# A change to a kernel

A Trainium2 kernel in Tile for eight cores. Each change is traced through the code before it is run; then its result is given, and at the end why.

## The inputs

From the reference program:

~~~python
D_MODEL = 1024
BATCH = 1
SEQ = 256
DEPTH = 1
HG_HEADS = 4
HG_DK = 128
HG_DV = 128
HG_KEY_WIDTH = HG_HEADS * HG_DK
HG_WIDTH = HG_HEADS * HG_DV
HG_CHUNK = 64
MB_HEADS = 8
MB_DH = 64
MB_WIDTH = MB_HEADS * MB_DH
MB_BLOCK = 256
MB_TOPK = 3
MB_QCHUNK = 16
REL_BUCKETS = 32
REL_MAX_DIST = 128
N_GROUPS = 4
EXPERTS_PER_GROUP = 8
N_EXPERTS = N_GROUPS * EXPERTS_PER_GROUP
TOP_K = 2
EXPERT_HIDDEN = 512
MOE_BLOCK = 128
DN_ALPHA = (2.0 * DEPTH) ** 0.25
DN_BETA = (8.0 * DEPTH) ** -0.25
NORM_EPS = 1e-5
IN_SIZES = (HG_KEY_WIDTH, HG_KEY_WIDTH, HG_WIDTH, HG_WIDTH, MB_WIDTH, MB_WIDTH, MB_WIDTH, D_MODEL, D_MODEL)
IN_COLS = sum(IN_SIZES)
kernel_name = 'hybrid_hgrn2_moba_hmoe_block'
_drawn_inputs = setup_float32
def setup_float32(seed: int = 0) -> dict:
    key = jax.random.key(0)
    ks = jax.random.split(key, 20)
    f32 = jnp.float32
    L = DEPTH
    def normal(k, shape, std):
        return jax.random.normal(k, shape, f32) * std
    col_scale = jnp.concatenate([jnp.full((n,), s, f32) for n, s in
                                 zip(IN_SIZES, (1.0, 1.0, DN_BETA, 1.0, 1.0, 1.0, DN_BETA, 1.0, 1.0))])
    return {
        'x': normal(ks[0], (BATCH, SEQ, D_MODEL), 1.0),
        'w_in': normal(ks[1], (L, D_MODEL, IN_COLS), D_MODEL ** -0.5) * col_scale,
        'b_in': normal(ks[2], (L, IN_COLS), 0.02),
        'lb_logits': normal(ks[3], (L + 1, HG_KEY_WIDTH), 0.5),
        'hg_norm_g': 1.0 + normal(ks[4], (L, HG_WIDTH), 0.1),
        'rel_bias': normal(ks[5], (REL_BUCKETS, MB_HEADS), 0.5),
        'w_proj_a': normal(ks[6], (L, HG_WIDTH, D_MODEL), DN_BETA * HG_WIDTH ** -0.5),
        'w_proj_b': normal(ks[7], (L, MB_WIDTH, D_MODEL), DN_BETA * MB_WIDTH ** -0.5),
        'w_out': normal(ks[8], (L, D_MODEL, D_MODEL), DN_BETA * D_MODEL ** -0.5),
        'ln1_g': 1.0 + normal(ks[9], (L, D_MODEL), 0.1),
        'ln1_b': normal(ks[10], (L, D_MODEL), 0.02),
        'w_group': normal(ks[11], (L, D_MODEL, N_GROUPS), D_MODEL ** -0.5),
        'b_group': normal(ks[12], (L, N_GROUPS), 0.01),
        'w_expert': normal(ks[13], (L, D_MODEL, N_EXPERTS), D_MODEL ** -0.5),
        'b_expert': normal(ks[14], (L, N_EXPERTS), 0.01),
        'w_gate_up': normal(ks[15], (L, N_EXPERTS, D_MODEL, 2 * EXPERT_HIDDEN), D_MODEL ** -0.5),
        'w_down': normal(ks[16], (L, N_EXPERTS, EXPERT_HIDDEN, D_MODEL), DN_BETA * EXPERT_HIDDEN ** -0.5),
        'ln2_g': 1.0 + normal(ks[17], (L, D_MODEL), 0.1),
        'ln2_b': normal(ks[18], (L, D_MODEL), 0.02),
    }
def setup_float32(seed=0):
    import zlib
    import numpy as np
    out = dict(_drawn_inputs(seed))
    spreads = {}
    factors = {'b_in': 4.448,
     'lb_logits': 6.653,
     'hg_norm_g': 3.82,
     'rel_bias': 4.593,
     'b_group': 15.424,
     'b_expert': 22.48,
     'ln2_b': 2.925}
    for name, (base, spread) in spreads.items():
        noise = np.random.default_rng([zlib.crc32(name.encode()), seed]).standard_normal(out[name].shape)
        drawn = base * np.exp(spread * noise) if base else spread * noise
        out[name] = __import__('jax').numpy.asarray(drawn.astype(out[name].dtype))
    for name, factor in factors.items():
        out[name] = (out[name] * factor).astype(out[name].dtype)
    return out
def setup_inputs():
    return {k: jnp.asarray(v).astype(jnp.bfloat16) for k, v in setup_float32(0).items()}
~~~

## The kernel

This version passes the check below.

~~~python
import contextlib
import math
import ml_dtypes
import numpy as np
import concourse.bass as bass
from concourse import mybir
from concourse.libnrt import PhysicalAddress, dma_engine_bitmask_d2d, get_dma_mask_from_physical, logical_to_physical_core_id
BF = mybir.dt.bfloat16
F32 = mybir.dt.float32
ALU = mybir.AluOpType
ACTF = mybir.ActivationFunctionType
AX = mybir.AxisListType
ALPHA = 2.0 ** 0.25
EPS = 1e-5
LEVELS = (64, 32, 16, 8, 4, 2, 1)
CAP = 64
DEPTH = 6
N0, N1, N2, N3 = 10, 8, 5, 3
N4 = 53 - N0 - N1 - N2 - N3
GROUPS = [list(range(8))]
def input_shard_spec():
    A = ("core_a", "core_b", "hbm")
    return {
        "w_gate_up": (None, A, None, None),
        "w_down": (None, A, None, None),
        "w_out": (None, A[:2], None),
        "w_proj_a": (None, None, A[:2]),
        "w_proj_b": (None, None, A[:2]),
    }
def _bucket(d):
    if d < 16:
        return d
    v = np.float32(np.log(np.float32(d) / np.float32(16))) / np.float32(math.log(128 / 16)) * np.float32(16)
    return min(16 + int(np.float32(v)), 31)
def _tables():
    cols, off = [], {}
    def put(name, arr):
        off[name] = sum(c.shape[1] for c in cols)
        cols.append(arr.reshape(128, -1).astype(np.float32))
    oh = np.zeros((128, 384))
    for i in range(384):
        if i >= 128:
            oh[_bucket(i - 128), i] = 1
        else:
            oh[32, i] = -1e30
    put("oh", oh[:, ::-1])
    rw = np.zeros((128, 128))
    for m in range(128):
        rw[m // 16, m] = 1
    put("rows", rw)
    return np.concatenate(cols, 1).astype(ml_dtypes.bfloat16), off
def kernel(tc, ins, outs):
    nc = tc.nc
    out = outs[0]
    V, S, G, T, Q = nc.vector, nc.scalar, nc.gpsimd, nc.tensor, nc.sync
    tab, off = _tables()
    NT = tab.shape[1]
    tab_d = nc.inline_tensor(tab, name="k_tab")
    SYNC = mybir.DependencyInfo(mybir.DependencyClass.Sync, mybir.DependencyReason.DATA)
    def dep(a, b, why):
        tc.add_manual_dep(a.ins, b.ins.name, SYNC, reason=why)
    with (
        tc.tile_pool(name="w", bufs=1) as wp,
        tc.tile_pool(name="s", bufs=1) as sp,
        tc.tile_pool(name="ps", bufs=8, space=bass.MemoryType.PSUM) as pp,
        tc.tile_pool(name="dr", bufs=1, space=bass.MemoryType.DRAM) as dp,
    ):
        def sb(name, shape, dt=F32, tag=None):
            return sp.tile(shape, dt, name=name, tag=tag or name)
        def psf(name):
            return pp.tile([128, 512], F32, name=name, tag="ps")
        def psb(name):
            return pp.tile([128, 1024], BF, name=name, tag="ps")
        with contextlib.ExitStack() as ctx:
            hm = sb("hm", [128, 1024], BF)
            p1r = sb("p1r", [128, 2, 1024], BF)
            x1n = sb("x1n", [128, 8, 256], BF)
            cA = sb("cA", [128, 2, 32])
            cM = sb("cM", [128, 2, 32], BF)
            p2r = sb("p2r", [128, 2, 1024], BF)
            x2n = sb("x2n", [128, 8, 256], BF)
            recvs = [hm, p1r, x1n, cM, cA, p2r, x2n]
            ctx.enter_context(tc.manual_schedule())
            cc = ctx.enter_context(tc.collective(replica_groups=GROUPS, shared_outs=[r[:] for r in recvs], sems=14))
            se = cc.sems
            def xchg(k, dst, src, **kw):
                inc = cc.remote_dma_broadcast_einops(dst, src, remote_sem=se[k], **kw)
                cc.wait_inc(se[k], inc, acquire=[dst])
            x = sb("x", [128, 2, 1024], BF)
            cst = sb("cst", [128, NT], BF)
            wi = wp.tile([128, 8, 960], BF, name="wi")
            bi = sb("bi", [1, 960], BF)
            ones = sb("ones", [128, 512], BF)
            xsrc = ins["x"][0].rearrange("(a p) d -> p a d", p=128)
            win = ins["w_in"][0]
            loads = []
            def paced(o, i, lag=3, **kw):
                c = Q.dma_start(out=o, in_=i, **kw)
                if len(loads) >= lag:
                    dep(c, loads[-lag], "keep the queues short")
                loads.append(c)
            def load_t(eng, name, w):
                eng.dma_start(out=cst[:, off[name] : off[name] + w], in_=tab_d[:, off[name] : off[name] + w])
            wgu = wp.tile([128, 4, 8, 1024], BF, name="wgu")
            rows = wgu[0:1, 3].rearrange("o k n -> o (k n)")
            lbr, ngr_, bir = rows[:, 0:1024], rows[:, 1024:1536], rows[:, 1536:7168]
            rbf = sb("rbf", [33, 8], BF)
            G.memset(rbf[:], 1.0)
            Q.dma_start(out=x[:, 0], in_=xsrc[:, 0])
            S.dma_start(out=x[:, 1], in_=xsrc[:, 1])
            pq = nc.sync.partition_id()
            pt = nc.tensor.partition_id()
            S.dma_start(out=lbr.rearrange("o (s n) -> o s n", s=2), in_=ins["lb_logits"][:, :].unsqueeze(0))
            S.dma_start(out=rbf[0:32, :], in_=ins["rel_bias"][:, :])
            S.dma_start(out=cst[0:33, off["oh"] : off["oh"] + 512], in_=tab_d[0:33, off["oh"] : off["oh"] + 512])
            S.dma_start(out=ngr_, in_=ins["hg_norm_g"][0:1, :])
            S.preload_act_table_set("natural_log_exp_and_others")
            tms = sb("tms", [128, 128])
            G.iota(tms[:], pattern=[[1, 128]], base=0, channel_multiplier=-1, allow_small_or_imprecise_dtypes=True)
            V.memset(ones[:], 1.0)
            ident = sb("ident", [128, 128], BF)
            V.tensor_scalar(ident[:], tms[:], 0.0, None, ALU.is_equal)
            ident = ident[:]
            mown = sb("mown", [128, 8, 128], BF)
            V.tensor_scalar(mown[:, 7], tms[:], 0.0, None, ALU.is_ge)
            for l, h in enumerate(LEVELS):
                c_ = mown[:, 7].rearrange("p (n w) -> p n w", w=2 * h)
                V.tensor_tensor(out=mown[:, l].rearrange("p (n w) -> p n w", w=2 * h), in0=c_, in1=c_[:, :, h - 1 : h].broadcast_to([128, 64 // h, 2 * h]), op=ALU.not_equal)
            pv = nc.vector.partition_id()
            hv = pv // 2
            mprev = sb("mprev", [128, 128], BF)
            ltri = sb("ltri", [128, 128], BF)
            V.tensor_scalar(mprev[:], tms[:], 0.0, None, ALU.is_lt)
            V.tensor_scalar(ltri[:], tms[:], 0.0, None, ALU.is_gt)
            head = pq // 2
            segs, pos = {}, 0
            for name, base, n in (
                ("i", 1024 + head * 128, 128), ("f", 512 + head * 128, 128), ("g", 1536 + head * 128, 128),
                ("q", head * 128, 128), ("v", 3072 + pq * 64, 64), ("mq", 2048 + pq * 64, 64),
                ("mk", 2560 + pq * 64, 64),
                ("gt", 3584 + pq % 2 * 1024 + head * 256, 256),
            ):
                segs[name] = (pos, n, base)
                pos += n
            boff = {"q": 0, "f": 128, "i": 256, "g": 384, "mq": 512, "mk": 576, "v": 640, "gt": 704}
            def load_w(name, lag=3):
                p0, n, base = segs[name]
                paced(wi[:, :, p0 : p0 + n], win[:, bass.ds(base, n)].rearrange("(k p) n -> p k n", p=128), lag)
            load_w("f")
            load_w("q")
            Asb = sb("Asb", [128, 128], BF)
            G.memset(Asb[:], 0.0)
            nhalf = sb("nhalf", [128, 1])
            G.memset(nhalf[:], -0.5)
            epsr = sb("epsr", [128, 2])
            G.memset(epsr[:, 0:1], 0.0)
            G.memset(epsr[:, 1:2], EPS)
            par = sb("par", [128, 2])
            G.iota(par[:], pattern=[[1, 2]], base=0, channel_multiplier=0, allow_small_or_imprecise_dtypes=True)
            onef = sb("onef", [1, 128])
            G.memset(onef[:], 1.0)
            lnr = sb("lnr", [8, 4, 256], BF)
            G.dma_start(out=bir, in_=ins["b_in"][0:1, :])
            for n, nm_ in enumerate(("ln1_g", "ln1_b", "ln2_g", "ln2_b")):
                ap0 = ins[nm_][0:1, :]
                G.dma_start(out=lnr[:, n, :], in_=bass.AP(ap0.tensor, ap0.offset, [[0, 2], [256, 4], [1, 256]]))
            wr = sb("wr", [128, 8, 36], BF)
            wrg = sb("wrg", [128, 8, 4], BF)
            wre = sb("wre", [128, 8, 32], BF)
            G.dma_start(out=wrg[:], in_=ins["w_group"][0].rearrange("(p k) e -> p k e", k=8))
            G.dma_start(out=wre[:], in_=ins["w_expert"][0].rearrange("(p k) e -> p k e", k=8))
            br = sb("br", [1, 36], BF)
            G.dma_start(out=br[:, 0:4], in_=ins["b_group"][0:1, :])
            G.dma_start(out=br[:, 4:36], in_=ins["b_expert"][0:1, :])
            t33 = sb("t33", [128, 33])
            for b in range(4):
                G.iota(t33[32 * b : 32 * b + 32], pattern=[[1, 33]], base=-1, channel_multiplier=-1, allow_small_or_imprecise_dtypes=True)
            mask = sb("mask", [128, 6, 32], BF)
            G.memset(mask[:], 0.0)
            G.tensor_scalar(mask[:, 5], t33[:, 1:33], 0.0, None, ALU.is_equal)
            G.tensor_scalar(t33[:], t33[:], 0.0, None, ALU.is_ge)
            for l, h in enumerate(LEVELS[2:]):
                n = 16 // h
                mid, lo_ = (t33[:, c : c + 2 * h * (n - 1) + 1 : 2 * h].unsqueeze(2).broadcast_to([128, n, h]) for c in (h, 0))
                G.tensor_tensor(out=mask[:, l].rearrange("p (n w) -> p n w", w=2 * h)[:, :, h : 2 * h], in0=mid, in1=lo_, op=ALU.subtract)
            load_w("mq")
            load_w("mk")
            load_w("i", 4)
            load_w("v")
            load_w("g")
            load_w("gt")
            wpt = wp.tile([128, 2, 1024], BF, name="wpt")
            wo = wp.tile([128, 2, 1024], BF, name="wo")
            paced(wpt[:, 0].rearrange("p (h n) -> p h n", h=4), ins["w_proj_a"][0].rearrange("(h p) n -> p h n", p=128), cond=1 - pq % 2)
            paced(wpt[:, 1].rearrange("p (h n) -> p h n", h=4), ins["w_proj_b"][0].rearrange("(h p) n -> p h n", p=128), 4, cond=pq % 2)
            paced(wo[:], ins["w_out"][0].rearrange("(m p) n -> p m n", p=128), 5)
            wd = wp.tile([128, 4, 4, 1024], BF, name="wd")
            chunks, parts = [], []
            def part_gu(e):
                gu = ins["w_gate_up"][0, e].rearrange("(k p) n -> p k n", p=128)
                for c in range(8):
                    parts.append((wgu[:, e, c], gu[:, c]))
            def part_dn(e, k, n_):
                parts.append((wd[:, e, k, n_], ins["w_down"][0, e].rearrange("(k p) n -> p k n", p=128)[:, k, n_]))
            for e in range(4):
                part_gu(e)
                for c in range(4 if e < 2 else 0):
                    part_dn(e, c, slice(0, 1024))
            for k in range(2):
                for e in (2, 3):
                    part_dn(e, slice(2 * k, 2 * k + 2), slice(0, 512))
            for c in (512, 768):
                part_dn(2, slice(0, 4), slice(c, c + 256))
                for k in ((0, 4),) if c == 512 else ((0, 2), (2, 3), (3, 4)):
                    part_dn(3, slice(*k), slice(c, c + 256))
            for i in (23, 16, 9):
                parts[i : i + 1] = [tuple(t[:, h : h + 512] for t in parts[i]) for h in (0, 512)]
            def stream(n, after=None):
                for i in range(n):
                    o, s_ = parts[len(chunks)]
                    c = Q.dma_start(out=o, in_=s_)
                    if i == 0 and after is not None:
                        dep(c, after, "leave the queues to the exchange")
                    prev = (loads + chunks)[-DEPTH]
                    dep(c, prev, "pace the weight stream")
                    chunks.append(c)
            stream(N0)
            jf = sb("jf", [128, 1])
            al_h = float(np.float32(ml_dtypes.bfloat16(ALPHA)))
            def warm(n):
                pw = psf("pwm")
                for _ in range(n):
                    T.matmul(pw[:], lhsT=ones[:, 0:128], rhs=ones[:], start=True, stop=True)
            warm(4)
            xT = sb("xT", [128, 8, 256], BF)
            def x_t(a):
                for kh in range(2):
                    pt_ = psb("xtp")
                    for k in range(4):
                        kk_ = 4 * kh + k
                        T.transpose(pt_[:, k * 128 : (k + 1) * 128], x[:, a, kk_ * 128 : (kk_ + 1) * 128], ident)
                    eng = V.tensor_copy if kh == 0 else S.copy
                    eng(xT[:, 4 * kh : 4 * kh + 4, a * 128 : (a + 1) * 128], pt_[:, 0:512].rearrange("p (k t) -> p k t", k=4))
            x_t(0)
            lbd = sb("lbd1", [1, 2, 128])
            l0 = lbr[:, bass.ds(hv * 128, 128)]
            l1 = lbr[:, bass.ds(hv * 128 + 512, 128)]
            V.tensor_tensor(out=lbd[:, 0], in0=l1, in1=l0, op=ALU.subtract)
            V.tensor_tensor(out=lbd[:, 1], in0=l0, in1=l1, op=ALU.subtract)
            V.tensor_scalar(lbd[:], lbd[:], 40.0, None, ALU.min)
            rbt = sb("rbt", [33, 1], BF)
            V.tensor_copy(rbt[:], rbf[:, bass.ds(pv, 1)])
            x_t(1)
            xO = sb("xO", [128, 8, 128], BF)
            V.tensor_copy(xO[:], xT[:, :, bass.ds((pv % 2) * 128, 128)])
            for b0, r0, n_, w_, d_ in ((0, 0, 4, 128, hv * 128), (512, 2048, 3, 64, pv * 64), (704, 3584, 1, 256, pv % 2 * 1024 + hv * 256)):
                src_ = bir[:, r0 : r0 + n_ * (512 if r0 < 3584 else 2048)].rearrange("o (s n) -> o s n", s=n_)
                V.tensor_copy(bi[0:1, b0 : b0 + n_ * w_].rearrange("o (s n) -> o s n", s=n_), src_[:, :, bass.ds(d_, w_)])
            V.tensor_copy(jf[:], par[:, bass.ds(pv % 2, 1)])
            ngr = sb("ngr", [1, 128], BF)
            V.tensor_copy(ngr[:], ngr_[:, bass.ds(hv * 128, 128)])
            def proj_tok(o, lhs, name):
                p0, n, _ = segs[name]
                for k in range(8):
                    T.matmul(o, lhsT=lhs[:, k], rhs=wi[:, k, p0 : p0 + n], start=(k == 0), stop=False)
                T.matmul(o, lhsT=ones[0:1, 0:128], rhs=bi[0:1, boff[name] : boff[name] + n], start=False, stop=True)
            def proj_col(o, rhs, name, ntok, m=0):
                p0, n, _ = segs[name]
                p0, n, b0 = p0 + 128 * m, min(n, 128), boff[name] + 128 * m
                for k in range(8):
                    T.matmul(o, lhsT=wi[:, k, p0 : p0 + n], rhs=rhs[:, k], start=(k == 0), stop=False)
                T.matmul(o, lhsT=bi[0:1, b0 : b0 + n], rhs=ones[0:1, 0:ntok], start=False, stop=True)
            x0 = xT[:, :, 0:128]
            x1_ = xT[:, :, 128:256]
            def b2(ap, n):
                return ap.unsqueeze(1).broadcast_to([ap.shape[0], n, ap.shape[1]])
            def fl(ap):
                return ap.rearrange("p a b -> p (a b)")
            BIGE = float(2.0**62)
            S.activation(lbd[:], lbd[:], ACTF.Exp)
            S.activation(lbd[:], lbd[:], ACTF.Ln, bias=1.0)
            S.activation(lbd[:], lbd[:], ACTF.Exp, scale=-1.0)
            warm(1)
            pf = psf("pf")
            proj_tok(pf[:, 128:256], x0, "f")
            proj_tok(pf[:, 0:128], xO, "f")
            ef = sb("ef", [128, 2, 128])
            S.activation(fl(ef[:]), pf[:, 0:256], ACTF.Exp, scale=-1.0)
            V.tensor_scalar(ef[:], ef[:], BIGE, None, ALU.min)
            plb = psf("plb")
            T.matmul(plb[:, 0:256], lhsT=onef[:], rhs=fl(lbd[:]), start=True, stop=True)
            lb_ = plb[:, 0:128]
            oml = sb("oml", [128, 128])
            S.copy(oml[:], plb[:, 128:256])
            ohp = psf("ohp")
            o_ = off["oh"]
            T.matmul(ohp[:, 0:384], lhsT=rbt[:].broadcast_to([33, 128]), rhs=cst[0:33, o_ : o_ + 384], start=True, stop=True)
            png = psf("png")
            T.matmul(png[:, 0:128], lhsT=ones[0:1, 0:128], rhs=ngr[:], start=True, stop=True)
            L1 = sb("L1", [128, 2, 128])
            L2 = sb("L2", [128, 2, 128])
            tl = sb("tl", [128, 2, 128])
            V.tensor_tensor(out=tl[:], in0=ef[:], in1=b2(lb_, 2), op=ALU.mult)
            S.activation(L1[:], ef[:], ACTF.Ln, bias=1.0)
            S.activation(L2[:], tl[:], ACTF.Ln, bias=1.0)
            wrow = sb("wrow", [128, 384], BF)
            V.tensor_copy(wrow[:], ohp[:, 0:384])
            tb = sb("tb", [128, 256], BF)
            w0 = wrow[0:1, :]
            G.dma_start(out=tb[:], in_=bass.AP(w0.tensor, w0.offset + 127, [[384, 1], [-1, 128], [1, 256]]))
            pqt = psf("pqt")
            proj_col(pqt[:, 0:128], xO, "q", 128)
            lf = sb("lf", [128, 2, 128])
            lhi = sb("lhi", [128, 2, 128], BF)
            llo = sb("llo", [128, 2, 128], BF)
            V.tensor_tensor(out=lf[:], in0=L2[:], in1=L1[:], op=ALU.subtract)
            V.tensor_copy(lhi[:], lf[:])
            V.tensor_tensor(out=llo[:], in0=lf[:], in1=lhi[:], op=ALU.subtract)
            rf = sb("rf", [128, 2, 128])
            S.activation(rf[:], L1[:], ACTF.Exp, scale=-1.0)
            G.tensor_tensor(out=ef[:], in0=ef[:], in1=b2(oml[:], 2), op=ALU.mult)
            e16 = sb("e16", [128, 16])
            V.tensor_reduce(out=e16[:], in_=ident.rearrange("p (u w) -> p w u", w=16), axis=AX.X, op=ALU.add)
            sel = sb("sel", [128, 2, 32], BF)
            G.memset(sel[:], 0.0)
            selx = sb("selx", [128, 2, 2, 32], BF)
            G.memset(selx[:], 0.0)
            seltok = sb("seltok", [128, 128])
            G.memset(seltok[:], 0.0)
            G.tensor_copy(sel[:].rearrange("p q (u w) -> p (q u) w", w=16)[:, 0::3], e16[:].unsqueeze(1).broadcast_to([128, 2, 16]))
            for b in (0, 64):
                G.tensor_scalar(seltok[b : b + 64, b : b + 64].rearrange("p (u w) -> p u w", w=16), e16[b : b + 64].unsqueeze(1).broadcast_to([64, 4, 16]), 1.0 / 1024, None, ALU.mult)
            G.tensor_copy(wr[:, :, 0:4], wrg[:])
            G.tensor_copy(wr[:, :, 4:36], wre[:])
            iota = sb("iota", [128, CAP])
            G.iota(iota[:], pattern=[[1, CAP]], base=-1000, channel_multiplier=0, allow_small_or_imprecise_dtypes=True)
            eq = sb("eq", [128, 128])
            S.activation(eq[:], pqt[:, 0:128], ACTF.Exp, scale=-1.0)
            V.tensor_scalar(eq[:], eq[:], BIGE, None, ALU.min)
            S.activation(eq[:], eq[:], ACTF.Ln, bias=1.0)
            S.activation(eq[:], eq[:], ACTF.Exp, scale=-1.0)
            kb = sb("kb", [128, 2, 128], BF)
            V.tensor_tensor(out=kb[:], in0=ef[:], in1=rf[:], op=ALU.mult)
            qT = sb("qT", [128, 128], BF)
            V.tensor_tensor(out=qT[:], in0=pqt[:, 0:128], in1=eq[:], op=ALU.mult)
            pm = psf("pm")
            proj_col(pm[0:64, 0:256], xT, "mq", 256)
            E = sb("E", [128, 9, 128], BF)
            QE = sb("QE", [128, 8, 128], BF)
            KE = sb("KE", [128, 7, 128], BF)
            for hlf in (1, 0):
                pe = psf("pe")
                for src, st in ((lhi, True), (llo, False)):
                    T.matmul(pe[:], lhsT=src[:, 0], rhs=fl(mown[:, 4 * hlf : 4 * hlf + 4]), start=st, stop=not st)
                S.activation(fl(E[:, 4 * hlf : 4 * hlf + 4]), pe[:], ACTF.Exp)
                if hlf:
                    pk = psb("pk")
                    for a in range(2):
                        T.transpose(pk[:, a * 128 : (a + 1) * 128], kb[:, a], ident)
                    kT = sb("kT", [128, 2, 128], BF)
                    V.tensor_copy(fl(kT[:]), pk[:, 0:256])
            pe = psf("pe")
            for src, st in ((lhi, True), (llo, False)):
                T.matmul(pe[:, 0:128], lhsT=src[:, 1], rhs=mprev[:], start=st, stop=not st)
            S.activation(E[:, 8], pe[:, 0:128], ACTF.Exp)
            proj_col(pm[0:64, 256:512], xT, "mk", 256)
            V.tensor_tensor(out=QE[:, 4:8], in0=E[:, 4:8], in1=b2(qT[:], 4), op=ALU.mult)
            V.tensor_tensor(out=KE[:, 4:7], in0=E[:, 4:7], in1=b2(kT[:, 0], 3), op=ALU.mult)
            V.tensor_tensor(out=QE[:, 0:4], in0=E[:, 0:4], in1=b2(qT[:], 4), op=ALU.mult)
            V.tensor_tensor(out=KE[:, 0:4], in0=E[:, 0:4], in1=b2(kT[:, 0], 4), op=ALU.mult)
            KP = sb("KP", [128, 128], BF)
            V.tensor_tensor(out=KP[:], in0=E[:, 8], in1=kT[:, 1], op=ALU.mult)
            mq = sb("mq", [64, 256], BF)
            mk = sb("mk", [64, 256], BF)
            S.mul(mq[:], pm[0:64, 0:256], 0.125)
            S.copy(mk[:], pm[0:64, 256:512])
            pS = psf("pS")
            for b in range(4):
                sl = slice(32 * b, 32 * b + 32)
                for l in range(6):
                    kl = KE[:, 2 + l, sl] if l < 5 else kT[:, 0, sl]
                    ql = QE[:, 2 + l, sl] if l < 5 else qT[:, sl]
                    T.matmul(pS[sl, l * 32 : l * 32 + 32], lhsT=kl, rhs=ql, start=True, stop=True, tile_position=(0, 32 * b))
            pA = psf("pA")
            T.matmul(pA[:, 0:128], lhsT=KP[:], rhs=QE[:, 7], start=True, stop=True)
            T.matmul(pA[0:64, 192:256], lhsT=KE[:, 0, 0:64], rhs=QE[:, 0, 64:128], start=True, stop=True)
            T.matmul(pA[0:32, 160:192], lhsT=KE[:, 1, 0:32], rhs=QE[:, 1, 32:64], start=True, stop=True)
            T.matmul(pA[64:96, 224:256], lhsT=KE[:, 1, 64:96], rhs=QE[:, 1, 96:128], start=True, stop=True)
            pz = psf("pz")
            T.matmul(pz[:, 0:128], lhsT=mq[:, 0:128], rhs=mk[:, 0:128], start=True, stop=False)
            T.matmul(pz[:, 0:128], lhsT=ident, rhs=tb[:, 128:256], start=False, stop=True)
            T.matmul(pz[:, 128:384], lhsT=mq[:, 128:256], rhs=mk[:], start=True, stop=False)
            T.matmul(pz[:, 128:384], lhsT=ident, rhs=tb[:], start=False, stop=True)
            pi = psf("pi")
            proj_tok(pi[:, 0:128], xO, "i")
            proj_tok(pi[:, 128:256], x0, "i")
            Sm = sb("Sm", [128, 6, 32])
            V.tensor_tensor(out=fl(Sm[:]), in0=pS[:, 0:192], in1=fl(mask[:]), op=ALU.mult)
            AsT = sb("AsT", [128, 32], BF)
            with nc.allow_low_precision("one nonzero term per sum"):
                V.tensor_reduce(out=AsT[:], in_=Sm[:].rearrange("p a b -> p b a"), axis=AX.X, op=ALU.add)
            nm = sb("nm", [128, 2])
            V.tensor_reduce(out=nm[:, 0:1], in_=pz[:, 0:128], axis=AX.X, op=ALU.max, negate=True)
            V.tensor_reduce(out=nm[:, 1:2], in_=pz[:, 128:384], axis=AX.X, op=ALU.max, negate=True)
            APv = sb("APv", [128, 128], BF)
            S.mul(APv[:], pA[:, 0:128], jf[:])
            S.copy(Asb[0:64, 64:128], pA[0:64, 192:256])
            S.copy(Asb[0:32, 32:64], pA[0:32, 160:192])
            S.copy(Asb[64:96, 96:128], pA[64:96, 224:256])
            for b in range(4):
                sl = slice(32 * b, 32 * b + 32)
                S.copy(Asb[sl, sl], AsT[sl])
            pb = sb("pb", [128, 384], BF)
            rsum = sb("rsum", [128, 2])
            S.activation(pb[:, 0:128], pz[:, 0:128], ACTF.Exp, bias=nm[:, 0:1], accum_out=rsum[:, 0:1])
            S.activation(pb[:, 128:384], pz[:, 128:384], ACTF.Exp, bias=nm[:, 1:2], accum_out=rsum[:, 1:2])
            rr = sb("rr", [128, 2])
            V.reciprocal(rr[:], rsum[:])
            V.tensor_scalar(pb[:, 0:128], pb[:, 0:128], rr[:, 0:1], None, ALU.mult)
            V.tensor_scalar(pb[:, 128:384], pb[:, 128:384], rr[:, 1:2], None, ALU.mult)
            rs_ = sb("rs_", [128, 1])
            vi = sb("vi", [128, 2, 128], BF)
            S.copy(fl(vi[:]), pi[:, 0:256])
            pv_ = psf("pv")
            proj_tok(pv_[:, 0:64], x0, "v")
            proj_tok(pv_[:, 64:128], x1_, "v")
            pg = psf("pg")
            proj_tok(pg[:, 0:128], xO, "g")
            eg = sb("eg", [128, 128])
            S.activation(eg[:], pg[:, 0:128], ACTF.Exp, scale=-1.0)
            po = psf("po")
            T.matmul(po[:, 0:128], lhsT=APv[:], rhs=vi[:, 1], start=True, stop=False)
            T.matmul(po[:, 0:128], lhsT=Asb[:], rhs=vi[:, 0], start=False, stop=True)
            junk = sb("junk", [128, 128])
            ss = sb("ss", [128, 1])
            S.activation(junk[:], po[:, 0:128], ACTF.Square, accum_out=ss[:])
            V.tensor_scalar(eg[:], eg[:], BIGE, None, ALU.min)
            S.activation(eg[:], eg[:], ACTF.Ln, bias=1.0)
            S.activation(eg[:], eg[:], ACTF.Exp, scale=-1.0)
            V.tensor_scalar(ss[:], ss[:], 128 * EPS, None, ALU.add)
            G.tensor_tensor(out=rs_[:], in0=ss[:], in1=nhalf[:], op=ALU.pow)
            mv = sb("mv", [128, 2, 64], BF)
            V.tensor_copy(mv[:].rearrange("t a d -> t (a d)"), pv_[:, 0:128])
            gg = sb("gg", [128, 128])
            V.tensor_tensor(out=gg[:], in0=pg[:, 0:128], in1=eg[:], op=ALU.mult)
            V.scalar_tensor_tensor(out=gg[:], in0=gg[:], scalar=128**0.5, in1=png[:, 0:128], op0=ALU.mult, op1=ALU.mult)
            on = sb("on", [128, 128], BF)
            V.scalar_tensor_tensor(out=on[:], in0=po[:, 0:128], scalar=rs_[:], in1=gg[:], op0=ALU.mult, op1=ALU.mult)
            def tanh_half(o, i):
                S.activation(o, i, ACTF.Tanh, scale=0.5)
            sg = sb("sg", [128, 2, 256])
            def gate(m):
                pgt = psf("pgt")
                proj_col(pgt[:, 0:256], xT, "gt", 256, m)
                tanh_half(sg[:, m], pgt[:, 0:256])
            gate(0)
            ppt = psb("ppt")
            for c in range(3):
                T.transpose(ppt[:, c * 128 : (c + 1) * 128], pb[:, c * 128 : (c + 1) * 128], ident)
            pT = sb("pT", [128, 384], BF)
            V.tensor_copy(pT[:], ppt[:, 0:384])
            pmo = psf("pmo")
            T.matmul(pmo[0:64, 0:128], lhsT=mv[:, 0], rhs=pT[:, 0:128], start=True, stop=True)
            T.matmul(pmo[0:64, 128:256], lhsT=mv[:, 0], rhs=pT[:, 128:256], start=True, stop=False)
            T.matmul(pmo[0:64, 128:256], lhsT=mv[:, 1], rhs=pT[:, 256:384], start=False, stop=True)
            mo_ = sb("mo_", [64, 256], BF)
            mo_i = V.tensor_copy(mo_[:], pmo[0:64, 0:256])
            pot = psb("pot")
            T.transpose(pot[:, 0:128], on[:], ident)
            hg = sb("hg", [128, 128], BF)
            hg_i = V.tensor_copy(hg[:], pot[:, 0:128])
            gate(1)
            p1 = sb("p1", [128, 2, 1024], BF, "p12")
            x1b = sb("x1b", [128, 256], BF)
            cw = sb("cw", [32, 32])
            x2b = sb("x2b", [128, 256], BF)
            lnp = sb("lnp", [128, 4, 256], BF)
            def layer_norm(n, src, start):
                pss, pst = [psf("pl") for _ in range(2)], psf("pst")
                st, mv_ = (sb("ln%d%s" % (n, c), [128, w]) for c, w in (("s", 2), ("m", 4)))
                jk, jd = sb("ln%dj" % n, [128, 256], F32, "lnjk"), sb("ln%dd" % n, [128, 256], F32, "lnjd")
                for ps in pss:
                    start(ps)
                for q in range(4):
                    ql = q % 2
                    for ps in pss:
                        for a in range(2):
                            b0 = 64 * a + 32 * (q // 2)
                            T.matmul(ps[b0 : b0 + 32, 0:256], lhsT=sel[:, ql],
                                     rhs=src[:, a, q * 256 : q * 256 + 256], start=False, stop=(ql == 1), tile_position=(0, b0), skip_group_check=True)
                v = pss[0][:, 0:256]
                S.activation(jk[:], pss[1][:, 0:256], ACTF.Square, accum_out=st[:, 1:2])
                V.tensor_scalar(jd[:], v, 1.0, 0.0, ALU.mult, ALU.add, accum_out=st[:, 0:1])
                T.matmul(pst[:, 0:2], lhsT=seltok[:], rhs=st[:], start=True, stop=True)
                V.tensor_scalar(mv_[:, 2:3], pst[:, 0:1], pst[:, 0:1], pst[:, 1:2], ALU.mult, ALU.subtract)
                S.activation(mv_[:, 3:4], mv_[:, 2:3], ACTF.Sqrt, bias=epsr[:, 1:2], scale=-1.0)
                V.scalar_tensor_tensor(out=jd[:], in0=v, scalar=pst[:, 0:1], in1=lnp[:, n], op0=ALU.subtract, op1=ALU.mult)
                V.reciprocal(mv_[:, 3:4], mv_[:, 3:4])
                return jd[:], mv_[:, 3:4]
            for arm in tc.SwitchCoreId([mybir.EngineType.Pool], n=128):
                rank, base = arm.logical % 8, arm.logical - arm.logical % 8
                pieces = {False: [], True: []}
                for side, src in ((1, mo_[:]), (0, hg[:])):
                    dsts = {False: [], True: []}
                    dst = hm[:, rank * 128 : rank * 128 + 128]
                    if side:
                        dst = hm[64 * (rank % 2) : 64 * (rank % 2) + 64, rank // 2 * 256 : rank // 2 * 256 + 256]
                    for q in range(side, 8, 2):
                        to = logical_to_physical_core_id(base + q, arm.node_id_4)
                        pa = PhysicalAddress.from_phys(to, node_id=arm.node_id_4)
                        own = get_dma_mask_from_physical(int(arm) % 128, to) == 0xFFFF
                        dsts[own].append(bass.Dst(dst, rid=pa.rid, pnc=pa.pnc, write_sem=se[0].sem))
                    for own, d in dsts.items():
                        if d:
                            pieces[own].append(([bass.Src(src)], d))
                link = dma_engine_bitmask_d2d()
                cc.remote_dma_fused([bass.RemoteDMATransfer(dma_engine_mask=0xFFFF ^ link if own else link, pieces=p) for own, p in pieces.items() if p])
            cc.wait_inc(se[0], 64, acquire=[hm[:]])
            stream(N1, hg_i)
            for c, f in enumerate((al_h, ALPHA - al_h)):
                V.tensor_scalar(selx[:, c].rearrange("p q (u w) -> p (q u) w", w=16)[:, 0::3], ident[:, bass.ds(pv * 16, 16)].unsqueeze(1).broadcast_to([128, 2, 16]), f, None, ALU.mult)
            for h in range(2):
                plr = psf("plr")
                T.matmul(plr[:], lhsT=cst[0:8, off["rows"] : off["rows"] + 128], rhs=lnr[:, 2 * h : 2 * h + 2].rearrange("p a b -> p (a b)"), start=True, stop=True)
                V.tensor_copy(lnp[:, 2 * h : 2 * h + 2].rearrange("p a b -> p (a b)"), plr[:])
            warm(2)
            py_ = psf("py_")
            wps = wpt[:, bass.ds(pt % 2, 1)][:, 0]
            for m in range(2):
                for h in range(4):
                    T.matmul(py_[:, m * 256 : m * 256 + 256], lhsT=wps[:, h * 256 + m * 128 : h * 256 + m * 128 + 128], rhs=hm[:, h * 256 : h * 256 + 256], start=(h == 0), stop=(h == 3))
            ub = sb("ub", [128, 2, 256], BF)
            for a in range(2):
                c = slice(128 * a, 128 * a + 128)
                V.scalar_tensor_tensor(out=ub[:, :, c], in0=sg[:, :, c], scalar=1.0, in1=py_[:].rearrange("p (m t) -> p m t", m=2)[:, :, c], op0=ALU.add, op1=ALU.mult)
            inc = 0
            for a in range(2):
                for hf in range(2):
                    po2 = psf("po2")
                    for m in range(2):
                        T.matmul(po2[:], lhsT=ub[:, m, a * 128 : (a + 1) * 128], rhs=wo[:, m, hf * 512 : hf * 512 + 512], start=(m == 0), stop=(m == 1))
                    h = slice(hf * 512, hf * 512 + 512)
                    p1_i = S.mul(p1[:, a, h], po2[:], 0.5)
                    k = 3 if a and hf else 2
                    n_ = cc.remote_dma_broadcast_einops(p1r[:, a, h], p1[:, a, h], remote_sem=se[k], rearrange="R (S p) f -> S (R p) f")
                    inc = n_ if k == 3 else inc + n_
                    if (a, hf) == (1, 0):
                        cc.wait_inc(se[2], inc, acquire=[p1r[:, 0], p1r[:, 1, 0:512]])
            cc.wait_inc(se[3], inc, acquire=[p1r[:, 1, 512:1024]])
            S.preload_act_table_set("sqrt_and_others")
            marks = []
            def start1(ps):
                for c in range(2):
                    for ql in range(2):
                        for a in range(2):
                            for qh in range(2):
                                b0 = 64 * a + 32 * qh
                                i = T.matmul(ps[b0 : b0 + 32, 0:256], lhsT=selx[:, c, ql], rhs=x[:, a, qh * 512 + ql * 256 : qh * 512 + ql * 256 + 256],
                                         start=(c == 0 and ql == 0), stop=False, tile_position=(0, b0), skip_group_check=True)
                                marks.append(i)
                                if len(marks) == 8:
                                    stream(N2, i)
            t1, r1 = layer_norm(0, p1r, start1)
            x1_i = V.scalar_tensor_tensor(out=x1b[:], in0=t1, scalar=r1, in1=lnp[:, 1], op0=ALU.mult, op1=ALU.add)
            xchg(4, x1n[:], x1b[:], repeat="R (b p) f -> S (R p) b f", sizes={"p": 16})
            stream(N3, x1_i)
            x1f = sb("x1f", [128, 256], F32, "ef")
            V.scalar_tensor_tensor(out=x1f[:], in0=t1, scalar=r1, in1=lnp[:, 1], op0=ALU.mult, op1=ALU.add)
            S.preload_act_table_set("natural_log_exp_and_others")
            px = psf("px")
            ownq = ident.rearrange("p (a q t) -> p q a t", a=2, q=4)
            for k in range(8):
                for q in range(4):
                    T.matmul(px[32 * q : 32 * q + 32, 32 * k : 32 * k + 32], lhsT=x1b[:, k::8], rhs=ownq[:, q], start=True, stop=True, tile_position=(0, 32 * q), skip_group_check=True)
            xt1 = sb("xt1", [128, 8, 32], BF)
            S.copy(fl(xt1[:]), px[:, 0:256])
            plg = psf("plg")
            for k in range(8):
                T.matmul(plg[0:32, 0:36], lhsT=xt1[:, k], rhs=wr[:, k], start=(k == 0), stop=False)
            T.matmul(plg[0:32, 0:36], lhsT=ones[0:1, 0:32], rhs=br[:], start=False, stop=True)
            lg = plg[0:32, 0:36]
            warm(7)
            rt = sb("rt", [32, 8])
            V.tensor_reduce(out=rt[:, 1:2], in_=lg[:, 0:4], axis=AX.X, op=ALU.max, negate=True)
            ge = sb("ge", [32, 4])
            S.activation(ge[:], lg[:, 0:4], ACTF.Exp, bias=rt[:, 1:2], accum_out=rt[:, 2:3])
            gm = sb("gm", [32, 4])
            V.tensor_scalar(gm[:], lg[:, 0:4], rt[:, 1:2], 0.0, ALU.add, ALU.is_lt)
            em = sb("em", [32, 4, 8])
            V.scalar_tensor_tensor(out=em[:], in0=gm[:].unsqueeze(2).broadcast_to([32, 4, 8]), scalar=-1e30, in1=lg[:, 4:36].rearrange("p (g e) -> p g e", g=4), op0=ALU.mult, op1=ALU.add)
            m8 = sb("m8", [32, 8])
            emf = em[:].rearrange("p g e -> p (g e)")
            m8_i = V.max(out=m8[:], in_=emf)
            rm = sb("rm", [32, 32], BF)
            V.tensor_scalar(rm[:], emf, m8[:, 1:2], None, ALU.is_ge)
            xchg(13, cM[:], rm[:], repeat="R (a p) e -> S (R p) a e", sizes={"p": 16})
            V.tensor_scalar(rt[:, 3:4], m8[:, 0:1], -1.0, None, ALU.mult)
            ee = sb("ee", [32, 32])
            S.activation(ee[:], emf, ACTF.Exp, bias=rt[:, 3:4])
            nu = sb("nu", [32, 32])
            V.scalar_tensor_tensor(out=nu[:], in0=emf, scalar=m8[:, 1:2], in1=ee[:], op0=ALU.is_ge, op1=ALU.mult, accum_out=rt[:, 4:5])
            V.tensor_tensor(out=rt[:, 5:6], in0=rt[:, 4:5], in1=rt[:, 2:3], op=ALU.mult)
            V.reciprocal(rt[:, 6:7], rt[:, 5:6])
            V.tensor_scalar(cw[:], nu[:], rt[:, 6:7], None, ALU.mult)
            xc = sb("xc", [128, 256], F32, "rf")
            G.tensor_scalar(xc[:], x1f[:], ALPHA, None, ALU.mult)
            xch = sb("xch", [128, 256], BF)
            xcl = sb("xcl", [128, 256], BF)
            G.tensor_copy(xch[:], xc[:])
            G.tensor_tensor(out=xcl[:], in0=xc[:], in1=xch[:], op=ALU.subtract)
            stream(N4, m8_i)
            S.preload_act_table_set("silu_and_others")
            xchg(5, cA[:], cw[:], repeat="R (a p) e -> S (R p) a e", sizes={"p": 16})
            slb = sb("slb", [128, 8], BF)
            V.tensor_copy(slb[:].rearrange("p (a e) -> p a e", a=2), cM[:, :, bass.ds(pv * 4, 4)])
            pp_ = psf("pp_")
            lt = ltri[:]
            T.matmul(pp_[:, 0:4], lhsT=lt, rhs=slb[:, 0:4], start=True, stop=True)
            T.matmul(pp_[:, 4:8], lhsT=lt, rhs=slb[:, 4:8], start=True, stop=False)
            T.matmul(pp_[:, 4:8], lhsT=ones[:, 0:128], rhs=slb[:, 0:4], start=False, stop=True)
            pcn = psf("pcn")
            for a in range(2):
                T.matmul(pcn[:, 0:4], lhsT=ones[:, 0:128], rhs=slb[:, 4 * a : 4 * a + 4], start=(a == 0), stop=(a == 1))
            warm(2)
            pos_ = sb("pos_", [128, 8])
            V.scalar_tensor_tensor(out=pos_[:], in0=slb[:], scalar=-1000.0, in1=pp_[:, 0:8], op0=ALU.mult, op1=ALU.add)
            P = sb("P", [128, 8, CAP], BF)
            for a in range(2):
                e = slice(4 * a, 4 * a + 4)
                V.tensor_tensor(out=P[:, e], in0=iota[:].unsqueeze(1).broadcast_to([128, 4, CAP]), in1=pos_[:, e].unsqueeze(2).broadcast_to([128, 4, CAP]), op=ALU.is_equal)
            most = sb("most", [128, 1], mybir.dt.int32)
            V.tensor_reduce(out=most[:], in_=pcn[:, 0:4], axis=AX.X, op=ALU.max)
            cm = sb("cm", [128, 2, 4])
            cmf = cm[:].rearrange("p a e -> p (a e)")
            V.tensor_copy(cm[:], cA[:, :, bass.ds(pv * 4, 4)])
            PW = sb("PW", [128, 8, CAP], BF, "E")
            G.tensor_tensor(out=PW[:], in0=P[:], in1=cmf.unsqueeze(2).broadcast_to([128, 8, CAP]), op=ALU.mult)
            xg = sb("xg", [128, 8, 4 * CAP], BF, "xT")
            x1v = x1n[:].rearrange("p b f -> p (b f)")
            pgx = [psf("pgx") for _ in range(4)]
            for a in range(2):
                for d in range(8):
                    T.matmul(pgx[d // 2][:, (d % 2) * 256 : (d % 2) * 256 + 256], lhsT=x1v[:, a * 1024 + d * 128 : a * 1024 + d * 128 + 128],
                             rhs=P[:, 4 * a : 4 * a + 4].rearrange("p e c -> p (e c)"), start=(a == 0 and d % 2 == 0), stop=(a == 1), skip_group_check=True)
                    if a and d % 2:
                        eng = S.copy if d // 2 % 2 else V.tensor_copy
                        eng(xg[:, d - 1 : d + 1].rearrange("p a b -> p (a b)"), pgx[d // 2][:])
            p2 = sb("p2", [128, 2, 1024], BF, "p12")
            ysb = sb("ysb", [128, 2, 1024], BF, "x")
            ht = sb("ht", [128, 4, 4, CAP], BF, "QE")
            def gate_up(e, fill=0):
                pgu = psf("pgu")
                for k in range(8):
                    for m in range(8):
                        T.matmul(pgu[:, m * 64 : m * 64 + 64], lhsT=wgu[:, e, k, m * 128 : m * 128 + 128], rhs=xg[:, k, e * 64 : e * 64 + 64], start=(k == 0 and m == 0), stop=(k == 7), skip_group_check=True)
                    if fill and k >= 4:
                        warm(fill)
                sl = sb("sl%d" % e, [128, 256], F32, ("lbd", "lbB", "L1", "L2")[e])
                S.activation(sl[:], pgu[:, 0:256], ACTF.Silu)
                V.tensor_tensor(out=ht[:, e].rearrange("p a b -> p (a b)"), in0=pgu[:, 256:512], in1=sl[:], op=ALU.mult)
            def down(py, e, c, w, kts=range(4)):
                b0 = 64 * (e % 2)
                for kt in kts:
                    T.matmul(py[b0 : b0 + 64, :], lhsT=ht[:, e, kt], rhs=wd[:, e, kt, c : c + w], start=(kt == 0), stop=(kt == 3), tile_position=(0, b0))
            def ycopy(py, sh, hf):
                eng = S.copy if hf == 0 else V.tensor_copy
                eng(ysb[:, sh, hf * 512 : hf * 512 + 512], py[:])
            def more(e, pos2, fa, fb):
                wi2 = wp.tile([128, 7680], BF, name="wi2", tag="wi")
                xg2, ht2 = wi2[:, 0:512], wi2[:, 512:768]
                P2, PW2 = (wi2[:, c : c + 128].rearrange("p (a c) -> p a c", a=2) for c in (768, 896))
                h2, ysb2 = wi2[0:64, 1024:1536], wi2[0:64, 1536:2560]
                pwT2 = wi2[0:64, 2560:2816]
                sl2 = sb("more_s", [64, 512], F32, "mown")
                pe_ = sb("more_p", [128, 2, 2])
                V.tensor_copy(pe_[:, 0], pos2[:].rearrange("p (a e) -> p e a", a=2)[:, bass.ds(e, 1)])
                V.tensor_copy(pe_[:, 1], cm[:].rearrange("p a e -> p e a")[:, bass.ds(e, 1)])
                V.tensor_tensor(out=P2, in0=iota[:].unsqueeze(1).broadcast_to([128, 2, CAP]), in1=pe_[:, 0].unsqueeze(2).broadcast_to([128, 2, CAP]), op=ALU.is_equal)
                V.tensor_tensor(out=PW2, in0=P2, in1=pe_[:, 1].unsqueeze(2).broadcast_to([128, 2, CAP]), op=ALU.mult)
                for a in range(2):
                    T.matmul(fb[0:64, a * 128 : a * 128 + 128], lhsT=PW2[:, a], rhs=ident, start=True, stop=True)
                V.tensor_copy(pwT2, fb[0:64, 0:256])
                for d in range(8):
                    for a in range(2):
                        T.matmul(fa[:, d * 64 : d * 64 + 64], lhsT=x1v[:, a * 1024 + d * 128 : a * 1024 + d * 128 + 128], rhs=P2[:, a], start=(a == 0), stop=(a == 1))
                V.tensor_copy(xg2, fa[:])
                gu = wgu[:].rearrange("p e k n -> p e (k n)")
                dn = wd[:].rearrange("p e k n -> p e (k n)")
                for o, c in ((fa, 0), (fb, 512)):
                    for k in range(8):
                        T.matmul(o[0:64, :], lhsT=xg2[:, k * 64 : k * 64 + 64], rhs=gu[:, bass.ds(e, 1), k * 1024 + c : k * 1024 + c + 512][:, 0], start=(k == 0), stop=(k == 7))
                S.activation(sl2[:], fa[0:64, :], ACTF.Silu)
                V.tensor_tensor(out=h2, in0=fb[0:64, :], in1=sl2[:], op=ALU.mult)
                for k in range(4):
                    T.matmul(fa[:, k * 64 : k * 64 + 64], lhsT=h2[:, k * 128 : k * 128 + 128], rhs=ident[0:64, 0:64], start=True, stop=True)
                V.tensor_copy(ht2, fa[:, 0:256])
                for hf, o in enumerate((fa, fb)):
                    for k in range(4):
                        T.matmul(o[0:64, :], lhsT=ht2[:, k * 64 : k * 64 + 64], rhs=dn[:, bass.ds(e, 1), k * 1024 + hf * 512 : k * 1024 + hf * 512 + 512][:, 0], start=(k == 0), stop=(k == 3))
                    V.tensor_copy(ysb2[:, hf * 512 : hf * 512 + 512], o[0:64, :])
                for a, c, w in cols:
                    T.matmul(pcs[a, c, w], lhsT=pwT2[:, a * 128 : a * 128 + 128], rhs=ysb2[:, c : c + w], start=False, stop=False)
            gate_up(0)
            gate_up(1)
            ppw = psb("ppw")
            for sh in range(2):
                for a in range(2):
                    T.transpose(ppw[:, (2 * sh + a) * 128 : (2 * sh + a + 1) * 128], PW[:, 4 * a + 2 * sh : 4 * a + 2 * sh + 2].rearrange("p e c -> p (e c)"), ident)
            pwT = sb("pwT", [128, 4, 128], BF, "KE")
            V.tensor_copy(pwT[:].rearrange("p a b -> p (a b)"), ppw[:, 0:512])
            gate_up(2)
            for hf in range(2):
                py = psf("py")
                for k in range(4):
                    for e in (0, 1):
                        down(py, e, hf * 512, 512, kts=(k,))
                ycopy(py, 0, hf)
            cols = [(a, c, w) for c, w in ((0, 512), (512, 256), (768, 256)) for a in range(2)]
            pcs = {ac: psf("pc")[:, 0 : ac[2]] for ac in cols}
            def combine(ac, sh, last):
                a, c, w = ac
                T.matmul(pcs[ac], lhsT=pwT[:, 2 * sh + a], rhs=ysb[:, sh, c : c + w], start=(sh == 0), stop=last)
            for ac in cols:
                combine(ac, 0, False)
            n_most = nc.values_load(most[0:1, 0:1], min_val=0, max_val=256)
            with tc.If(n_most > CAP):
                fa, fb = psf("fa"), psf("fb")
                pos2 = sb("pos2", [128, 8])
                V.tensor_copy(pos2[:], pos_[:])
                with tc.For_i(CAP, n_most, CAP):
                    V.tensor_scalar(pos2[:], pos2[:], -float(CAP), None, ALU.add)
                    with tc.For_i(0, 4) as e:
                        more(e, pos2, fa, fb)
            gate_up(3)
            S.preload_act_table_set("sqrt_and_others")
            blocks = ((0, 512), (512, 256), (768, 256))
            pys = [psf("py") for _ in blocks]
            def dn(e, n):
                c, w = blocks[n]
                down(pys[n][:, 0:w], e, c, w)
            def ycp(n):
                c, w = blocks[n]
                S.copy(ysb[:, 1, c : c + w], pys[n][:, 0:w])
            def send_sums(n):
                c, w = blocks[n]
                for a in range(2):
                    combine((a, c, w), 1, True)
                    (S.copy if a else V.tensor_copy)(p2[:, a, c : c + w], pcs[a, c, w])
                xchg((6, 7, 11)[n], p2r[:, :, c : c + w], p2[:, :, c : c + w], rearrange="R (S p) a f -> S (R p) a f")
            dn(2, 0)
            dn(3, 0)
            ycp(0)
            dn(2, 1)
            send_sums(0)
            dn(3, 1)
            ycp(1)
            dn(2, 2)
            dn(3, 2)
            ycp(2)
            send_sums(1)
            send_sums(2)
            def start2(ps):
                T.matmul(ps[:, 0:256], lhsT=ident, rhs=xch[:], start=True, stop=False, skip_group_check=True)
                T.matmul(ps[:, 0:256], lhsT=ident, rhs=xcl[:], start=False, stop=False, skip_group_check=True)
            t2, r2 = layer_norm(2, p2r, start2)
            last = ((8, 0, 2), (9, 2, 2), (10, 4, 2), (12, 6, 2))
            for k, b, n in last:
                h = slice(16 * b, 16 * b + 16 * n)
                V.scalar_tensor_tensor(out=x2b[h], in0=t2[h], scalar=r2[h], in1=lnp[h, 3], op0=ALU.mult, op1=ALU.add)
                xchg(k, x2n[:, b : b + n], x2b[h], repeat="R (b p) f -> S (R p) b f", sizes={"p": 16})
        for (k, b, n), eng in zip(last, (Q, Q, Q, Q)):
            q = b % 4 * 256
            eng.dma_start(out=out[0, b // 4 * 128 : b // 4 * 128 + 128, q : q + 256 * n], in_=x2n[:, b : b + n].rearrange("p q f -> p (q f)"))
~~~

## The check

Each version is built for the chip and then run in the instruction-level simulator with its race detector on. The run must end, and the outputs must be finite and agree with the reference within bounds. A version can fail by a data race, a semaphore race, a deadlock, NaN or inf, wrong values, a read of memory that it has not written, or a refusal by the build. The simulator fills memory that was never written with NaN and refuses most reads of bytes that still belong to an earlier tile. Tile gives a tile its slot at its first write; tiles of one tag take their slots in the order in which the code first writes them, while other ready work may be reordered; a deadlock over slots is found when the kernel is built. The race detector takes semaphore waits and drains, with what follows from them, as order. Queue order serves between TensorE's matmuls and transposes, except in the row-tile case below; on another engine it does not order a compute instruction's write after an earlier compute instruction's read, whatever the distance. It also counts as data races, when nothing orders them, two engines on one PSUM bank and 32-partition quadrant, reads included; two matmuls from different row tiles of one tiling mode into one bank and quadrant; and two Pool instructions in which different Q7 cores both read or both write the same 16 partitions, the cores being counted from each operand's start partition. A wait on an engine's compute instruction covers its earlier compute instructions. Most reads of SBUF or PSUM bytes last written under another tensor's name are refused, padding included.

## Change 1, to the kernel above

~~~diff
--- before.py
+++ after.py
@@ -466,7 +466,7 @@
             mo_ = sb("mo_", [64, 256], BF)
             mo_i = V.tensor_copy(mo_[:], pmo[0:64, 0:256])
             pot = psb("pot")
-            T.transpose(pot[:, 0:128], on[:], ident)
+            pot_i = T.transpose(pot[:, 0:128], on[:], ident)
             hg = sb("hg", [128, 128], BF)
             hg_i = V.tensor_copy(hg[:], pot[:, 0:128])
             gate(1)
@@ -516,7 +516,7 @@
                 link = dma_engine_bitmask_d2d()
                 cc.remote_dma_fused([bass.RemoteDMATransfer(dma_engine_mask=0xFFFF ^ link if own else link, pieces=p) for own, p in pieces.items() if p])
             cc.wait_inc(se[0], 64, acquire=[hm[:]])
-            stream(N1, hg_i)
+            stream(N1, pot_i)
             for c, f in enumerate((al_h, ALPHA - al_h)):
                 V.tensor_scalar(selx[:, c].rearrange("p q (u w) -> p (q u) w", w=16)[:, 0::3], ident[:, bass.ds(pv * 16, 16)].unsqueeze(1).broadcast_to([128, 2, 16]), f, None, ALU.mult)
             for h in range(2):
@@ -715,6 +715,7 @@
                     for e in (0, 1):
                         down(py, e, hf * 512, 512, kts=(k,))
                 ycopy(py, 0, hf)
+            gate_up(3)
             cols = [(a, c, w) for c, w in ((0, 512), (512, 256), (768, 256)) for a in range(2)]
             pcs = {ac: psf("pc")[:, 0 : ac[2]] for ac in cols}
             def combine(ac, sh, last):
@@ -731,7 +732,6 @@
                     V.tensor_scalar(pos2[:], pos2[:], -float(CAP), None, ALU.add)
                     with tc.For_i(0, 4) as e:
                         more(e, pos2, fa, fb)
-            gate_up(3)
             S.preload_act_table_set("sqrt_and_others")
             blocks = ((0, 512), (512, 256), (768, 256))
             pys = [psf("py") for _ in blocks]
@@ -763,11 +763,13 @@
                 T.matmul(ps[:, 0:256], lhsT=ident, rhs=xch[:], start=True, stop=False, skip_group_check=True)
                 T.matmul(ps[:, 0:256], lhsT=ident, rhs=xcl[:], start=False, stop=False, skip_group_check=True)
             t2, r2 = layer_norm(2, p2r, start2)
-            last = ((8, 0, 2), (9, 2, 2), (10, 4, 2), (12, 6, 2))
-            for k, b, n in last:
-                h = slice(16 * b, 16 * b + 16 * n)
-                V.scalar_tensor_tensor(out=x2b[h], in0=t2[h], scalar=r2[h], in1=lnp[h, 3], op0=ALU.mult, op1=ALU.add)
-                xchg(k, x2n[:, b : b + n], x2b[h], repeat="R (b p) f -> S (R p) b f", sizes={"p": 16})
-        for (k, b, n), eng in zip(last, (Q, Q, Q, Q)):
-            q = b % 4 * 256
-            eng.dma_start(out=out[0, b // 4 * 128 : b // 4 * 128 + 128, q : q + 256 * n], in_=x2n[:, b : b + n].rearrange("p q f -> p (q f)"))
+            V.scalar_tensor_tensor(out=x2b[:], in0=t2, scalar=r2, in1=lnp[:, 3], op0=ALU.mult, op1=ALU.add)
+            for arm in tc.SwitchCoreId([mybir.EngineType.Pool], n=128):
+                rank, base = arm.logical % 8, arm.logical - arm.logical % 8
+                at = [PhysicalAddress.from_phys(logical_to_physical_core_id(base + q, arm.node_id_4), node_id=arm.node_id_4) for q in range(8)]
+                to = [dict(rid=pa.rid, pnc=pa.pnc, write_sem=se[8].sem) for pa in at]
+                pieces = [([bass.Src(x2b[16 * b : 16 * b + 16])], [bass.Dst(x2n[16 * rank : 16 * rank + 16, b], **to[0])]) for b in range(8)]
+                cc.remote_dma_fused([bass.RemoteDMATransfer(dma_engine_mask=dma_engine_bitmask_d2d(), pieces=pieces, tell=[bass.Dst(None, **t) for t in to[1:]])])
+            cc.wait_inc(se[8], 64, acquire=[x2n[:]])
+        for a in range(2):
+            (S if a else Q).dma_start(out=out[0, a * 128 : a * 128 + 128, :], in_=x2n[:, 4 * a : 4 * a + 4].rearrange("p q f -> p (q f)"))
~~~

### Trace

1. Hunks in order.
   - `pot_i = T.transpose(...)` names an existing instruction.
   - `stream(N1, pot_i)` moves the pacing edge of the second batch of weight loads from the VectorE copy `hg_i` to the TensorE transpose.
   - `gate_up(3)` moves from after the `tc.If` to before the `pcs` tiles. It touches PSUM tag `ps`, `sl3` (tag `L2`), `ht[:, 3]`, `wgu[:, 3]` and `xg`.
   - The tail replaces four sliced writes of `x2b` and four broadcasts (`se[8]`, `se[9]`, `se[10]`, `se[12]`) with one write, one `remote_dma_fused` on `se[8]` and one wait for 64. The four output DMAs become two, on Q and S.

2. The pacing edge. `dep(c, after, ...)` takes `.ins` of what it is given. The passing code already gives `stream(N2, i)` a matmul result, so a TensorE result has that attribute.
   - Could the earlier edge let a load overwrite live data? Batch N1 is parts 10 to 17.
   - Part counts: `part_gu(0)` gives 8 and `part_dn(0, ...)` gives 4, which is 0 to 11. `part_gu(1)` is 12 to 19 by original index. The splits at 23, 16 and 9 shift indices by one or two.
   - Batch N1 therefore lands in `wd[:, 0]` and `wgu[:, 1]`. The `rows` alias sits in `wgu[0:1, 3]` and is not reached.
   - `hg_i` was only a traffic delay, since no N1 destination is `hg`. The loads may now overlap the exchange, which costs time only.

3. Can the new edge form a cycle? `pot_i` needs `on`, which needs `pg`, `po` and `png`. These depend on `wi` columns and early constants, all loaded before N1 in Q's order. The edge runs forward, so the Q queue cannot wait on itself.

4. `gate_up(3)` and PSUM slots. Tag `ps` has 8 slots.
   - At the new place, `pgu` of expert 2 and the two `py` tiles have finished readers already issued (`S.activation`, the VectorE multiply, and `ycopy`).
   - Expert 3's `pgu` is read by Silu and by `in0=pgu[:, 256:512]`, then is free. Both readers precede the first `combine`.
   - Then six `pc` tiles become live and two slots remain. `fa, fb` take them inside the If. The tile from expert 3 needs nothing later, so it gives its slot back.
   - After the If, `pys` are three tiles in two slots. `pys[2]` is first written by `dn(2, 2)`, after `ycp(0)` freed the first, and `send_sums(0)` frees more. That part is unaltered, and no slot cycle appears.

5. Does `more` overwrite something that expert 3 now leaves live across the If? Its buffers are `wi2` (tag `wi`), `more_s` (tag `mown`), `more_p` and `pos2`.
   - `ht` has tag `QE`, `sl3` has tag `L2`, and neither is among them. `xg` is only read in the main path; `more` has its own `xg2`.
   - `wgu[:, 3]` is loaded by `stream(N4, m8_i)`, which was issued earlier on Q. The RAW dependence makes the matmul wait for the load, and the load does not wait for expert 3.

6. The activation table. `silu_and_others` is preloaded before expert 0. The moved Silu and the Silu in `more` both precede `preload_act_table_set("sqrt_and_others")`, so the set fits the uses.

7. The new `x2b` write: `t2` is `[128, 256]` fp32 in SBUF, `r2` is `[128, 1]`, `lnp[:, 3]` is bf16 SBUF, and all start at partition 0. The result is the same as four slices of 32 rows. The operands are legal.

8. The fused send, by hand. On the arm with `rank` 0, `at` holds eight addresses and `to` eight dictionaries carrying `rid`, `pnc` and `se[8]`.
   - Piece b=0: `x2b[0:16]` to `x2n[0:16, 0]` on `to[0]`.
   - Piece b=3: `x2b[48:64]` to `x2n[0:16, 3]` on `to[0]`.
   - Piece b=7: `x2b[112:128]` to `x2n[0:16, 7]` on `to[0]`.
   - On rank 5: `x2n[80:96, b]` for every b, again on `to[0]`. On rank 7: `x2n[112:128, b]`, on `to[0]`.
   - Core 0 of the group receives 8 senders × 16 partitions × 8 blocks, which fills the tile. The layout equals the old `"R (b p) f -> S (R p) b f"` there.

9. What do cores 1 to 7 receive? `tell=[bass.Dst(None, **t) for t in to[1:]]` has no data destination, only a semaphore. The old code used a broadcast whose result has an `S` dimension over all receivers. The index is `to[0]` in every piece, and no b or rank changes it. No other line writes `x2n`: the tile is created, listed in `recvs`, and written only by this exchange. On cores 1 to 7 the tile stays unwritten.

10. The semaphore count. In the first exchange one sender's transfer reaches one receiver once, and eight senders give 64, so a link-masked transfer is worth 8 per receiver. Told cores would get 8 × 8 = 64 if a tell counts like a transfer. For core 0, whether eight pieces with one destination count 8 or 64 per sender depends on helper code that is not printed; no finding is drawn from it. The other semaphores simply fall idle, and `se[1]` was idle already.

11. The output on cores 1 to 7. After `cc.wait_inc(se[8], 64, acquire=[x2n[:]])`, the loop `for a in range(2)` runs outside any core switch.
    - Trip a=0 on Q reads `x2n[:, 0:4]`, and a=1 on S reads `x2n[:, 4:8]`. Shapes are `[128, 1024]` into 128 rows of `out`, and on core 0 the values are right.
    - On the other seven cores both DMAs read bytes that nothing wrote. `x2n` has its own tag, so the bytes hold the NaN fill, which is copied to `out`.
    - Nothing printed makes the output of these cores unread, and the check names a read of unwritten memory as a failure in itself. A harness that examined only core 0 would miss it.

12. Weighing. The pacing edge, the moved `gate_up(3)`, its PSUM slots and the single `x2b` write all close. The certain fault is in step 11: seven cores acquire `x2n` on a semaphore alone and read it whole. It is met on every schedule. The count on core 0 is an open but lesser doubt. The forecast is a read of never-written memory at the output DMAs, with NaN in the output as the other form of the same fault. The remaining chance of a pass lies in a check that looks only at the first core.

Verdict before the run: it reads memory that it has not written, or goes out of bounds (chance of passing: 35 in 100).

### Result

The version read memory that it had not written, or went out of bounds.

~~~text
concourse.bass_interp.WorkerFailure: Worker process crashed during simulation: 2 (exit code 1), 3 (exit code 1), 4 (exit code 1), 5 (exit code 1), 6 (exit code 1), 7 (exit code 1), 8 (exit code 1)
Worker 2 raised RuntimeError: Attempt to read data for sbuf tensor x2n_111 (id: 12) accessed memory that's uninitialized
(The other workers' errors are in this exception's `raised`, and on stderr.)
~~~

## Trying a fix

Steps 9 and 11 found it: `to[0]` is the only data destination, so `x2n_111` stays unwritten on seven cores. The crashed workers 2 to 8 are seven, likely those told cores. The repair must push every block to all eight cores under one `se[8]` count.

~~~diff
--- before.py
+++ after.py
@@ -765,11 +765,5 @@
             t2, r2 = layer_norm(2, p2r, start2)
             V.scalar_tensor_tensor(out=x2b[:], in0=t2, scalar=r2, in1=lnp[:, 3], op0=ALU.mult, op1=ALU.add)
-            for arm in tc.SwitchCoreId([mybir.EngineType.Pool], n=128):
-                rank, base = arm.logical % 8, arm.logical - arm.logical % 8
-                at = [PhysicalAddress.from_phys(logical_to_physical_core_id(base + q, arm.node_id_4), node_id=arm.node_id_4) for q in range(8)]
-                to = [dict(rid=pa.rid, pnc=pa.pnc, write_sem=se[8].sem) for pa in at]
-                pieces = [([bass.Src(x2b[16 * b : 16 * b + 16])], [bass.Dst(x2n[16 * rank : 16 * rank + 16, b], **to[0])]) for b in range(8)]
-                cc.remote_dma_fused([bass.RemoteDMATransfer(dma_engine_mask=dma_engine_bitmask_d2d(), pieces=pieces, tell=[bass.Dst(None, **t) for t in to[1:]])])
-            cc.wait_inc(se[8], 64, acquire=[x2n[:]])
+            xchg(8, x2n[:], x2b[:], repeat="R (b p) f -> S (R p) b f", sizes={"p": 16})
         for a in range(2):
             (S if a else Q).dma_start(out=out[0, a * 128 : a * 128 + 128, :], in_=x2n[:, 4 * a : 4 * a + 4].rearrange("p q f -> p (q f)"))
~~~

The patched call has the form, shapes and dtype of the passing `xchg(4, x1n[:], x1b[:], ...)`, so all eight blocks of each sender reach every core, and the helper supplies the awaited count, which also removes the doubt over 64. The single `x2b` write, one semaphore and two output DMAs stay. The remaining risk is a fault that the crash hid, in the moved `gate_up(3)` or the earlier pacing edge; the trace closes both, so a pass is likely. Chance of passing: 90 in 100.

The patched version passed the check.

The run confirms that every core now receives `x2n`; the patched version was not run on a chip. The patch cures the fault but gives up the fused one-receiver send and its `tell`. The moved `gate_up(3)` and the pacing edge passed with the rest; no run tested either alone. "The repair must push every block to all eight cores" is too strong: output DMAs confined to the first core would also avoid the read, untried.

## Why change 1 failed

What decides is that an output DMA's read of a never-written SBUF tile fails by itself, which comes from the stated check. The wait is no protection: `cc.wait_inc(se[8], 64, acquire=[x2n[:]])` executes nothing and makes later accesses of `x2n` wait for the count. Before the change, the four `repeat=` broadcasts wrote every receiver. On a chip (not run) the seven cores would likely store leftover bytes, while the first core is sent every block; whether its wait for 64 covers them all is the count left open below.

The trace in hindsight. The forecast was right, by the true cause; steps 8, 9 and 11 decided it.

Step 3 is false in "all loaded before N1 in Q's order": `ngr_` comes by `S.dma_start` and `bir` by `G.dma_start`. The conclusion holds, because `hg_i` already came after the transpose.

Step 11's "A harness that examined only core 0 would miss it" is false: the simulator itself refused the read, as printed for worker 2, whichever outputs are compared. Step 12 repeats this as "a check that looks only at the first core". Step 11 is also false in "which is copied to `out`": the run stopped at the refused read, so that read stored no NaN.

Step 10 left two counts open. Worker 2, likely a told core, got past the wait to the read, so the tells evidently reached 64 there. The count that eight pieces give the first core stays open, since the patched version no longer uses them.

To carry over. When a broadcast is narrowed to one receiver and the others are only signalled, check each core's later reads of the destination: a met semaphore count does not show that the bytes were written there.
